# A change to a kernel

A Trainium2 kernel in Tile. Each change is traced through the code before it is run; then its result is given, and at the end why.

## The inputs

From the reference program:

~~~python
D_MODEL = 2048
BATCH = 1
SEQ = 512
DEPTH = 1
HEAD_DIM = 64
ATT_WIDTH = 1024
RWKV_WIDTH = 1024
MIX_WIDTH = ATT_WIDTH + RWKV_WIDTH
N_ATT_HEADS = ATT_WIDTH // HEAD_DIM
N_RWKV_HEADS = RWKV_WIDTH // HEAD_DIM
DIL_PATTERNS = ((128, 1), (512, 4), (2048, 16))
ATT_BLOCK = 128
ROPE_THETA = 10000.0
DECAY_LORA = 64
AAA_LORA = 64
GATE_LORA = 160
NORM_EPS = 1e-5
LNX_EPS = 64e-5
SHIFT_WIDTH = 3 * RWKV_WIDTH + DECAY_LORA + AAA_LORA + GATE_LORA
IN_WIDTH = 4 * ATT_WIDTH + SHIFT_WIDTH + RWKV_WIDTH
kernel_name = 'hymba_rwkv7_dilated_attention_hybrid'
_first_inputs = setup_inputs
_narrow_inputs = setup_inputs
~~~

The reference program's inputs, by name, type and shape:

~~~text
x: float32 [1, 512, 2048]
norm_g: float32 [1, 2048]
w_in: float32 [1, 2048, 8480]
shift_mu: float32 [1, 3360]
w0: float32 [1, 1024]
w2: float32 [1, 64, 1024]
a0: float32 [1, 1024]
a2: float32 [1, 64, 1024]
g2: float32 [1, 160, 1024]
k_k: float32 [1, 1024]
k_a: float32 [1, 1024]
r_k: float32 [1, 16, 64]
lnx_g: float32 [1, 1024]
lnx_b: float32 [1, 1024]
w_out: float32 [1, 2048, 2048]
final_g: float32 [2048]
~~~

## The kernel

This version passes the check below. Parts that the changes do not touch are left out, as marked.

~~~python
import math
from contextlib import ExitStack
import numpy as np
import concourse.bass as bass
import concourse.tile as tile
from concourse import mybir
from concourse.masks import make_identity
from concourse._compat import with_exitstack
F32 = mybir.dt.float32
F32R = mybir.dt.float32r
I32 = mybir.dt.int32
AF = mybir.ActivationFunctionType
ALU = mybir.AluOpType
AX = mybir.AxisListType
PSUM = bass.MemoryType.PSUM
DRAM = bass.MemoryType.DRAM
P = 128
T = 512
D = 2048
KT = D // P
NP = 8
C = 64
NCH = T // C
KAPPA = math.exp(-0.5)
EPS = 1e-5
LNX_EPS = 64e-5
VB = 352
PV = {}
_o = 0
for _n, _c in (("mu", 25), ("mu_gl", 2), ("w0", 8), ("a0", 8), ("k_k", 8), ("k_a", 8),
               ("r_k", 8), ("lnx_g", 8), ("lnx_b", 8), ("norm_g", 16)):
    PV[_n] = _o
    _o += _c
NPV = _o
@with_exitstack
def hymba_kernel(ctx: ExitStack, tc: tile.TileContext, xT, x, wa, wb, wo, pv, w2a2, g2, fg,
                 cst, rope, amask, bmask, out):
    nc = tc.nc
    ctx.enter_context(tc.manual_schedule())
    V, S, G, TE = nc.vector, nc.scalar, nc.gpsimd, nc.tensor
    hp = ctx.enter_context(tc.tile_pool(name="hp", bufs=1))
    cp = ctx.enter_context(tc.tile_pool(name="cp", bufs=1))
    wp = ctx.enter_context(tc.tile_pool(name="wp", bufs=3))
    kp = ctx.enter_context(tc.tile_pool(name="kp", bufs=1))
    sp = ctx.enter_context(tc.tile_pool(name="sp", bufs=4))
    pm = ctx.enter_context(tc.tile_pool(name="pm", bufs=4, space=PSUM))
    pp = ctx.enter_context(tc.tile_pool(name="pp", bufs=4, space=PSUM))
    dp = ctx.enter_context(tc.tile_pool(name="dp", bufs=1, space=DRAM))
    K2N, K4N, RAWN, AHEAD = 22, 8, 2, 2
    def k2(shape, name, dt=F32):
        return kp.tile(shape, dt, tag="k2", bufs=K2N, name=name)
    def k4(shape, name, dt=F32):
        return kp.tile(shape, dt, tag="k4", bufs=K4N, name=name)
    def ps(name, shape=(P, 512)):
        return pp.tile(list(shape), F32, tag="ps", name=name)
    def small(shape, name, bufs=12, dt=F32):
        return sp.tile(shape, dt, tag=f"s{shape[1]}", bufs=bufs, name=name)
    pvt = cp.tile([P, NPV], F32, name="pvt")
    nc.scalar.dma_start(pvt, pv)
    def col(n, i):
        return pvt[:, PV[n] + i:PV[n] + i + 1]
    csts = cp.tile([P, 386], F32, name="csts")
    nc.scalar.dma_start(csts, cst)
    ident = csts[:, 0:128]
    maskmq = csts[:, 128:256]
    bones = csts[:, 256:384]
    bmt = cp.tile([P, T], F32, name="bmt")
    nc.scalar.dma_start(bmt, bmask)
    dm = cp.tile([P, 256], F32, name="dm")
    nc.scalar.dma_start(dm, amask[:, 1280:1536])
    ones = cp.tile([P, P], F32, name="ones")
    V.memset(ones, 1.0)
    bonesr = cp.tile([P, P], F32R, name="bonesr")
    V.tensor_copy(bonesr, bones)
    hw0 = cp.tile([P, 16], F32, name="hw0")
    V.tensor_scalar(hw0, pvt[:, PV["w0"]:PV["w0"] + 16], 0.5, None, ALU.mult)
    hth, htl = [], []
    rstd = cp.tile([P, T], F32, name="rstd")
    rtok = cp.tile([P, 4], F32, name="rtok")
    kt_b, xt_b = [], []
    def prologue():
        acc = k2([P, T], "acc")
        feed.load(2)
        for k in range(KT):
            xk = k2([P, T], f"xk{k}")
            nc.sync.dma_start(xk, xT[k])
            if k == 0:
                feed.load(2)
            elif k in (6, 7):
                feed.load()
            hh = hp.tile([P, T], F32R, tag=f"hh{k}", name=f"hh{k}")
            hl = hp.tile([P, T], F32R, tag=f"hl{k}", name=f"hl{k}")
            S.activation(hh, xk, AF.Copy, scale=col("norm_g", k))
            V.scalar_tensor_tensor(hl, xk, col("norm_g", k), hh.bitcast(F32), ALU.mult, ALU.subtract)
            if k == 0:
                G.tensor_tensor(acc, xk, xk, ALU.mult)
                for _ in range(2):
                    feed.split(0)
                    feed.split(1)
            else:
                sq = k2([P, T], f"xsq{k}")
                S.activation(sq, xk, AF.Square)
                G.tensor_tensor(acc, acc, sq, ALU.add)
            if k in (8, 9):
                feed.split(0)
                feed.split(1)
                feed.load()
            hth.append(hh)
            htl.append(hl)
        start(rms(acc), 19.0)
        for i in range(2):
            kts = []
            for h in range(2):
                kt = cp.tile([P, NCH, C], F32, name=f"kt{i}{h}")
                G.tensor_copy(kt[H[h]], ident[H[h], H[h]][:, None, :].to_broadcast([64, NCH, C]))
                kts.append(kt)
            kt_b.append(kts)
            xt = cp.tile([P, NCH, C], F32, name=f"xtf{i}")
            G.memset(xt, 0.0)
            xt_b.append(xt)
    def rms(acc):
        pr = ps("pr")
        TE.matmul(pr, ones, acc, start=True, stop=True)
        V.tensor_scalar(rstd, pr, 1.0 / D, EPS, ALU.mult, ALU.add)
        prt = ps("prt")
        for t in range(4):
            TE.matmul(prt[:, t:t + 1], acc[:, t * P:(t + 1) * P], ones[:, 0:1], start=True, stop=True)
        V.tensor_scalar(rtok, prt[:, 0:4], 1.0 / D, EPS, ALU.mult, ALU.add)
        S.activation(rstd, rstd, AF.Sqrt)
        S.activation(rtok, rtok, AF.Sqrt)
        V.reciprocal(rstd, rstd)
        V.reciprocal(rtok, rtok)
        yield 0.9, 0.0
    chunks = []
    extra = {3}
    class Feeder:
        def __init__(self):
            self.loaded = self.split_done = self.taken = 0
            self.raw, self.hl = {}, {}
        def load(self, nparts=1):
            i = self.loaded
            if i >= len(chunks):
                return
            self.loaded += 1
            src, shape, name = chunks[i]
            n = shape[1] * shape[2]
            raw = wp.tile([P, 1024], F32, tag="raw", bufs=RAWN, name=f"raw{i}_{name}")
            dst = raw[:, :n].rearrange("p (a b) -> p a b", b=shape[2])
            w = shape[1] // nparts
            for a in range(0, shape[1], w):
                nc.sync.dma_start(dst[:, a:a + w, :], src[:, a:a + w, :])
            self.raw[i] = raw
        def split(self, part, nparts=2):
            i = self.split_done
            if i >= len(chunks) or i not in self.raw:
                return
            src, shape, name = chunks[i]
            n = shape[1] * shape[2]
            if part == 0:
                if i in extra:
                    self.hl[i] = (k4([P, 1024], f"whi{i}", F32R), k4([P, 1024], f"wlo{i}", F32R))
                else:
                    self.hl[i] = (wp.tile([P, 1024], F32R, tag="whi", name=f"whi{i}"),
                                  wp.tile([P, 1024], F32R, tag="wlo", name=f"wlo{i}"))
            hi, lo = self.hl[i]
            sl = slice(part * n // nparts, (part + 1) * n // nparts)
            raw = self.raw[i]
            S.activation(hi[:, sl], raw[:, sl], AF.Copy)
            V.tensor_tensor(lo[:, sl], raw[:, sl], hi[:, sl].bitcast(F32), ALU.subtract)
            if part == nparts - 1:
                self.split_done += 1
                del self.raw[i]
        def get(self):
            i = self.taken
            self.taken += 1
            src, shape, name = chunks[i]
            n = shape[1] * shape[2]
            hi, lo = self.hl.pop(i)
            return (hi[:, :n].rearrange("p (a b) -> p a b", b=shape[2]),
                    lo[:, :n].rearrange("p (a b) -> p a b", b=shape[2]))
        def tick(self, j):
            if self.split_done < self.taken + AHEAD or self.split_done in extra:
                if j in (1, 3):
                    self.split(j // 2)
            if j == 4 and self.loaded < self.split_done + RAWN:
                self.load()
    feed = Feeder()
    sides = []
    deferred = []
    def spend(us):
        for s_ in sides:
            s_[1] -= us
    def pump(us):
        spend(us)
        for s_ in list(sides):
            while s_[1] <= 0:
                try:
                    cost, wait = next(s_[0])
                except StopIteration:
                    sides.remove(s_)
                    break
                s_[1] = 0
                spend(cost)
                s_[1] = wait
    def start(gen, wait=0.0):
        sides.append([gen, wait])
    def after(n, fn):
        deferred.append([n, fn])
    def step(us):
        for d_ in list(deferred):
            d_[0] -= 1
            if d_[0] <= 0:
                deferred.remove(d_)
                d_[1]()
        pump(us)
    items = []
    def add_a(nt, name, fn):
        for kc in range(2):
            chunks.append((wa[nt, :, kc * 8:kc * 8 + 8, :], (P, 8, P), name))
        items.append(("a", name, fn))
    def add_aa(nts, names, fns):
        for kc in range(2):
            for nt, name in zip(nts, names):
                chunks.append((wa[nt, :, kc * 8:kc * 8 + 8, :], (P, 8, P), name))
        items.append(("aa", names, fns))
    def add_v(b, fn):
        for kc in range(8):
            chunks.append((wb[b, :, kc * 2:kc * 2 + 2, :], (P, 2, VB), f"v{b}"))
        items.append(("v", b, fn))
    def add_o(nb, fn):
        for kc in range(8):
            chunks.append((wo[nb, :, kc * 2:kc * 2 + 2, :], (P, 2, 512), f"o{nb}"))
        items.append(("o", nb, fn))
    def add_half(nb, half, fn, last):
        for kc in range(4):
            if last:
                extra.add(len(chunks))
            chunks.append((wo[nb, :, kc * 4:kc * 4 + 4, half * 256:half * 256 + 256], (P, 4, 256), f"o{nb}{half}"))
        items.append(("t" if last else "h", nb, fn))
    def add_call(fn):
        items.append(("c", None, fn))
    def run_main():
        for kind, name, fn in items:
            if kind == "c":
                fn()
            elif kind == "a":
                acc_ps = pm.tile([P, T], F32, tag="mm", name=f"mm_{name}")
                for kc in range(2):
                    hi, lo = feed.get()
                    for kk in range(8):
                        k = kc * 8 + kk
                        TE.matmul(acc_ps, hi[:, kk, :], hth[k], start=(k == 0), stop=False)
                        step(0.216)
                        TE.matmul(acc_ps, hi[:, kk, :], htl[k], start=False, stop=False)
                        step(0.216)
                        TE.matmul(acc_ps, lo[:, kk, :], hth[k], start=False, stop=(k == KT - 1))
                        feed.tick(kk)
                        step(0.216)
                after(2, lambda f=fn, a=acc_ps: f(a))
            elif kind == "aa":
                accs = [pm.tile([P, T], F32, tag="mm", name=f"mm_{nm}") for nm in name]
                for kc in range(2):
                    hl = [feed.get() for _ in name]
                    for kk in range(8):
                        k = kc * 8 + kk
                        for i, (hi, lo) in enumerate(hl):
                            TE.matmul(accs[i], hi[:, kk, :], hth[k], start=(k == 0), stop=False)
                            step(0.216)
                            TE.matmul(accs[i], hi[:, kk, :], htl[k], start=False, stop=False)
                            step(0.216)
                            TE.matmul(accs[i], lo[:, kk, :], hth[k], start=False, stop=(k == KT - 1))
                            feed.tick((2 * kk + i) % 8)
                            step(0.216)
                for i, f in enumerate(fn):
                    after(2 + 30 * i, lambda f=f, a=accs[i]: f(a))
            elif kind == "h":
                accs = [pm.tile([P, 256], F32, tag="mm", name=f"mh{t}") for t in range(4)]
                for kc in range(4):
                    hi, lo = feed.get()
                    for kk in range(4):
                        k = kc * 4 + kk
                        for t in range(4):
                            tsl = slice(t * P, (t + 1) * P)
                            TE.matmul(accs[t], mh[k][:, tsl], hi[:, kk, :], start=(k == 0), stop=False)
                            TE.matmul(accs[t], mh[k][:, tsl], lo[:, kk, :], start=False, stop=False)
                            step(0.216)
                            TE.matmul(accs[t], ml[k][:, tsl], hi[:, kk, :], start=False, stop=(k == KT - 1))
                            feed.tick((kk * 4 + t) % 8)
                            step(0.108)
                after(2, lambda f=fn, a=accs: f(a))
            elif kind == "t":
                hl = [feed.get() for _ in range(4)]
                for t in range(4):
                    tsl = slice(t * P, (t + 1) * P)
                    a = pp.tile([P, 256], F32, tag="ps", name=f"mt{t}")
                    for k in range(KT):
                        hi, lo = (w[:, k % 4, :] for w in hl[k // 4])
                        TE.matmul(a, mh[k][:, tsl], hi, start=(k == 0), stop=False)
                        TE.matmul(a, mh[k][:, tsl], lo, start=False, stop=False)
                        TE.matmul(a, ml[k][:, tsl], hi, start=False, stop=(k == KT - 1))
                        step(0.324)
                    fn(t, a)
            else:
                n = VB if kind == "v" else 512
                while deferred and kind == "v":
                    deferred.pop(0)[1]()
                pool, tag = (pp, "ps") if kind == "o" and name % 2 else (pm, "mm")
                acc_ps = [pool.tile([P, 512], F32, tag=tag, name=f"m{kind}{name}{t}") for t in range(4)]
                hs_, ls_ = (hth, htl) if kind == "v" else (mh, ml)
                for kc in range(8):
                    hi, lo = feed.get()
                    for kk in range(2):
                        k = kc * 2 + kk
                        for t in range(4):
                            o = acc_ps[t][:, 0:n]
                            tsl = slice(t * P, (t + 1) * P)
                            us = 0.216 * n / 512
                            TE.matmul(o, hs_[k][:, tsl], hi[:, kk, :], start=(k == 0), stop=False)
                            step(us)
                            TE.matmul(o, hs_[k][:, tsl], lo[:, kk, :], start=False, stop=False)
                            step(us)
                            TE.matmul(o, ls_[k][:, tsl], hi[:, kk, :], start=False, stop=(k == KT - 1))
                            feed.tick(kk * 4 + t)
                            step(us)
                after(2, lambda f=fn, a=acc_ps: f(a))
    def drain():
        while sides or deferred:
            step(1.0)
    def shift_evac(src, mu, name, rows=P, scaled=True):
        u = k2([P, T + 1], f"u_{name}")
        G.memset(u[:rows, 0:1], 0.0)
        if scaled:
            V.tensor_tensor(u[:rows, 1:T + 1], src, rstd[:rows], ALU.mult)
        else:
            S.copy(u[:rows, 1:T + 1], src)
        d = k2([P, T], f"d_{name}")
        G.tensor_tensor(d[:rows], u[:rows, 0:T], u[:rows, 1:T + 1], ALU.subtract)
        V.scalar_tensor_tensor(d[:rows], d[:rows], mu, u[:rows, 1:T + 1], ALU.mult, ALU.add)
        return d
    def flip_t(o, i, idn, row):
        if row == 0:
            TE.transpose(o, i, idn)
        else:
            TE.matmul(o, i, idn, start=True, stop=True)
    spill = {}
    def spill_out(key, t):
        d = dp.tile([P, T], F32, name=f"sp_{key}")
        nc.sync.dma_start(d, t)
        spill[key] = d
    H = [slice(0, 64), slice(64, 128)]
    state = {}
    scanned, solved = set(), set()
    def c3(t):
        return t.rearrange("p (c t) -> p c t", t=C)
    def hilo(src, name):
        hi = k2([P, T], f"h_{name}", F32R)
        lo = k2([P, T], f"l_{name}", F32R)
        S.activation(hi, src, AF.Copy)
        V.tensor_tensor(lo, src, hi.bitcast(F32), ALU.subtract)
        return hi, lo
    wsp = {}
    def wprep(p):
        pc = slice(p * P, (p + 1) * P)
        wst = cp.tile([P, 2, P], F32, tag="wst", bufs=1, name=f"wst{p}")
        for h in range(2):
            nc.sync.dma_start(wst[H[h]], w2a2[:, pc].rearrange("(j p) n -> p j n", j=2))
        yield 0.0, 5.0
        wsh = cp.tile([P, 2, P], F32R, tag="wsh", bufs=1, name=f"wsh{p}")
        wsl = cp.tile([P, 2, P], F32R, tag="wsl", bufs=1, name=f"wsl{p}")
        S.activation(wsh, wst, AF.Copy)
        yield 0.0, 1.0
        V.tensor_tensor(wsl, wst, wsh.bitcast(F32), ALU.subtract)
        wsp[p] = (wsh, wsl)
    def pre(p, r, k, v):
        kt, xt = kt_b[p % 2], xt_b[p % 2]
        wsh, wsl = wsp.pop(p)
        kk = k2([P, T], f"kk{p}")
        S.activation(kk, k, AF.Copy, scale=col("k_k", p))
        sq = k2([P, T], f"sq{p}")
        S.activation(sq, kk, AF.Square)
        yield 0.0, 1.5
        sqh, sql = hilo(sq, f"sq{p}")
        yield 0.0, 1.5
        pw = ps(f"pw{p}")
        TE.matmul(pw, wsh[:, 0, :], tws[0], start=True, stop=False)
        TE.matmul(pw, wsl[:, 0, :], tws[0], start=False, stop=True)
        sw = k2([P, T], f"sw{p}")
        S.activation(sw, pw, AF.Tanh, bias=hw0[:, p:p + 1], scale=0.5)
        V.tensor_scalar(sw, sw, 0.5, 0.5, ALU.mult, ALU.add)
        yield 0.43, 0.6
        pa = ps(f"pa{p}")
        TE.matmul(pa, wsh[:, 1, :], tws[1], start=True, stop=False)
        TE.matmul(pa, wsl[:, 1, :], tws[1], start=False, stop=True)
        a = k2([P, T], f"a{p}")
        S.activation(a, pa, AF.Tanh, bias=hw0[:, 8 + p:9 + p], scale=0.5)
        cum = k2([P, T], f"cum{p}")
        V.tensor_tensor_scan(cum, bmt, sw, 0.0, ALU.mult, ALU.add)
        V.tensor_scalar(a, a, 0.5, 0.5, ALU.mult, ALU.add)
        yield 0.43, 0.6
        pss = ps(f"pss{p}")
        TE.matmul(pss, bonesr, sqh, start=True, stop=False)
        TE.matmul(pss, bonesr, sql, start=False, stop=True)
        W = k2([P, NCH, C + 1], f"W{p}")
        G.memset(W[:, :, 0:1], 1.0)
        S.activation(W[:, :, 1:C + 1], c3(cum), AF.Exp, scale=-KAPPA)
        wi = k2([P, NCH, C], f"wi{p}")
        S.activation(wi, c3(cum), AF.Exp, scale=KAPPA)
        sss = k2([P, T], f"sss{p}")
        S.copy(sss, pss)
        yield 0.43, 0.6
        ssd = dp.tile([2, T], F32, name=f"ssd{p}")
        for h in range(2):
            nc.sync.dma_start(ssd[h:h + 1], sss[64 * h:64 * h + 1])
        ssb = sp.tile([P, 32], F32, tag="ssb", bufs=2, name=f"ssb{p}")
        for g in range(4):
            nc.sync.dma_start(ssb[32 * g:32 * g + 32, :], ssd.rearrange("h (b t) -> (h b) t", t=32))
        bt = k2([P, T], f"bt{p}")
        V.tensor_tensor(bt, kk, a, ALU.mult)
        while p >= 2 and p - 2 not in scanned:
            yield 0.0, 0.6
        wc = small([P, NCH], f"wc{p}")
        V.tensor_copy(wc[:, :, None], W[:, :, C:C + 1])
        F = [k4([P, NCH, P], f"F{h}_{p}") for h in range(2)]
# ... lines 424 to 428 left out
        yield 0.0, 1.3
        V.tensor_scalar(a, a, -1.0, col("k_a", p), ALU.add, ALU.mult)
        V.scalar_tensor_tensor(k, a, 1.0, k, ALU.add, ALU.mult)
        ktl = k2([P, T], f"ktl{p}")
        V.tensor_tensor(c3(ktl), c3(k), wi, ALU.mult)
        V.scalar_tensor_tensor(r, r, col("r_k", p), k, ALU.mult, ALU.mult)
        yield 0.0, 3.0
        rh, rl = hilo(r, f"rk{p}")
        yield 0.0, 1.0
        mq = k4([P, NCH, P], f"mq{p}")
        mb = maskmq[:, None, :].to_broadcast([P, 4, P])
        for q in range(2):
            g1 = ps(f"g1_{p}{q}", (P, 4, P))
            for c4 in range(4):
                c = 4 * q + c4
# ... lines 444 to 447 left out
        md = dp.tile([2, NCH, 2, 32, 32], F32, name=f"md{p}")
        for h in range(2):
            for b in range(2):
                r0 = 64 * h + 32 * b
                nc.sync.dma_start(md[h, :, b].rearrange("c s t -> s c t"), mq[r0:r0 + 32, :, 32 * b:32 * b + 32])
        Mp = k4([P, 32, 32], f"Mp{p}")
        for g in range(4):
            nc.sync.dma_start(Mp[32 * g:32 * g + 32], md.rearrange("h c b s t -> (h c b) s t"))
        start(subst(p, Mp, ssb, xt), 6.0)
        for q in range(2):
            g2_ = ps(f"g2_{p}{q}", (P, 4, P))
            for c4 in range(4):
                c = 4 * q + c4
# ... lines 461 to 465 left out
        A = [k2([P, NCH, C], f"A{h}_{p}") for h in range(2)]
        btok = k2([P, NCH, C], f"btok{p}")
        def tok(src, flip, name):
            t_ps = ps(name, (P, NCH, C))
            for c in range(NCH):
                for h in range(2):
                    ho = H[1 - h] if flip else H[h]
                    flip_t(t_ps[ho, c, :], src[H[h], c * C:(c + 1) * C], ident[H[h], H[h]], ho.start)
            return t_ps
        t_ps = tok(bt, False, f"tb{p}")
        S.copy(btok, t_ps)
        yield 0.8, 0.65
        t_ps = tok(ktl, True, f"tk{p}")
        for h in range(2):
            S.copy(kt[h][H[1 - h]], t_ps[H[1 - h]])
        yield 0.8, 0.65
        t_ps = tok(v, True, f"tv{p}")
# ... lines 483 to 485 left out
        yield 0.8, 0.65
        pb = ps(f"pb{p}")
        TE.matmul(pb, bonesr, rh, start=True, stop=False)
        TE.matmul(pb, bonesr, rl, start=False, stop=True)
        bn = k2([P, T], f"bn{p}")
        V.tensor_tensor(bn, pb, v, ALU.mult)
        state[p] = dict(F=F, mq=mq, A=A, btok=btok, kt=kt, xt=xt, wc=wc, bn=bn)
        yield 0.43, 0.0
    SUBX = 7.0
    def subst(p, Mp, ssb, xt):
        while p >= 1 and p - 1 not in solved:
            yield 0.0, 0.6
        rn2 = sp.tile([P, 32], F32, tag="rn2", bufs=2, name=f"rn2_{p}")
        V.tensor_scalar(rn2, ssb, 1e-24, None, ALU.max)
        V.reciprocal(rn2, rn2)
        V.tensor_tensor(Mp, Mp, rn2[:, None, :].to_broadcast([P, 32, 32]), ALU.mult)
        XT = sp.tile([P, 8, 32], F32, tag="XT", bufs=1, name=f"XT{p}")
        tmp = sp.tile([P, 8, 32], F32, tag="Xtmp", bufs=1, name=f"Xtmp{p}")
        V.tensor_tensor(XT, dm.rearrange("p (c t) -> p c t", t=32), rn2[:, None, :].to_broadcast([P, 8, 32]), ALU.mult)
        yield 0.0, 1.5
        for j in range(31):
            n = 31 - j
            G.tensor_tensor(tmp[:, :, j + 1:32], XT[:, :, j:j + 1].to_broadcast([P, 8, n]),
                            Mp[:, j, j + 1:32][:, None, :].to_broadcast([P, 8, n]), ALU.mult)
            G.tensor_tensor(XT[:, :, j + 1:32], XT[:, :, j + 1:32], tmp[:, :, j + 1:32], ALU.add)
            yield 0.0, SUB0 + SUB1 * n
        solved.add(p)
        xd = dp.tile([2, NCH, 2, 32, 32], F32, name=f"xd{p}")
        xdf = xd.rearrange("h c b s t -> (h c b) s t")
        for g in range(4):
            nc.sync.dma_start(xdf[:, 8 * g:8 * g + 8, :], XT[32 * g:32 * g + 32])
        for h in range(2):
            for b in range(2):
                r0 = 64 * h + 32 * b
                nc.sync.dma_start(xt[r0:r0 + 32, :, 32 * b:32 * b + 32], xd[h, :, b].rearrange("c s t -> s c t"))
        yield 0.0, SUBX
        start(scan(p))
    HOP, SUB0, SUB1 = 0.86, 0.40, 0.04
    def scan(p):
        while p not in state or (p >= 1 and p - 1 not in scanned):
            yield 0.0, 0.6
        st = state.pop(p)
        F, mq, A, btok, kt, xt, wc = (st[n] for n in ("F", "mq", "A", "btok", "kt", "xt", "wc"))
        xn = k2([P, T], f"xn{p}")
        V.transpose(xn, xt.rearrange("p c t -> p (c t)"))
        yield 0.0, 1.0
        zp = ps(f"zp{p}", (P, NCH, C))
        for c in range(NCH):
            for h in range(2):
# ... lines 535 to 541 left out
        for c in range(NCH):
            for h in range(2):
                r0 = 64 * h
                TE.matmul(zp[r0:r0 + 32, c, 32:64], zs[r0 + 32:r0 + 64, c, :], xt[r0 + 32:r0 + 64, c, 32:64],
                          start=True, stop=True)
        S.copy(xt[0:32, :, 32:64], zp[0:32, :, 32:64])
        V.tensor_copy(xt[64:96, :, 32:64], zp[64:96, :, 32:64])
        yield 1.0, 1.1
        Y = ps(f"Y{p}", (P, NCH, C))
        for c in range(NCH):
            sc = ps(f"sc{p}_{c}")
            for h in range(2):
                TE.matmul(sc[H[h], 0:64], F[h][:, c, 0:C], A[h][:, c, :], start=True, stop=True)
            R = small([P, C], f"R{p}_{c}", bufs=4)
            S.copy(R, sc[:, 0:64])
            yield 0.15, HOP + 0.2
            for h in range(2):
                TE.matmul(sc[H[h], 64:128], xt[H[h], c, :], R[H[h]], start=True, stop=True)
            U = small([P, C], f"U{p}_{c}", bufs=4)
            S.copy(U, sc[:, 64:128])
            for h in range(2):
                TE.matmul(Y[H[h], c, :], F[h][:, c, C:P], A[h][:, c, :], start=True, stop=False)
            if c < NCH - 1:
                for h in range(2):
                    TE.matmul(sc[H[h], 256:320], kt[h][:, c, :], A[h][:, c, :], start=True, stop=False)
            yield 0.45, HOP
            if c < NCH - 1:
                for h in range(2):
                    TE.matmul(sc[H[h], 256:320], btok[H[h], c, :], U[H[h]], start=False, stop=True)
                S.activation(A[0][H[0], c + 1, :], sc[H[0], 256:320], AF.Copy, scale=wc[H[0], c:c + 1])
                S.activation(A[1][H[1], c + 1, :], sc[H[1], 256:320], AF.Copy, scale=wc[H[1], c:c + 1])
            for h in range(2):
                TE.matmul(Y[H[h], c, :], mq[H[h], c, C:P], U[H[h]], start=False, stop=True)
            yield 0.45, HOP
        scanned.add(p)
        mean = small([P, NCH], f"mean{p}")
        V.tensor_reduce(mean, Y, AX.X, ALU.add)
        V.tensor_scalar(mean, mean, -1.0 / 64, None, ALU.mult)
        yc = k2([P, NCH, C], f"yc{p}")
        V.tensor_tensor(yc, Y, mean[:, :, None].to_broadcast([P, NCH, C]), ALU.add)
        ysq = k2([P, NCH, C], f"ysq{p}")
        S.activation(ysq, yc, AF.Square)
        yield 0.0, 1.9
        var = small([P, NCH], f"var{p}")
        V.tensor_reduce(var, ysq, AX.X, ALU.add)
        V.tensor_scalar(var, var, 1.0 / 64, LNX_EPS, ALU.mult, ALU.add)
        yield 0.0, 0.6
        rs = yield from rsqrt(var, f"gn{p}")
        V.tensor_tensor(yc, yc, rs[:, :, None].to_broadcast([P, NCH, C]), ALU.mult)
        yield 0.0, 9.0
        pt = ps(f"yT{p}", (P, NCH, C))
        for c in range(NCH):
            for h in range(2):
                flip_t(pt[H[h], c, :], yc[H[h], c, :], ident[H[h], H[h]], 64 * h)
        yb = k2([P, T], f"yb{p}")
        S.activation(yb, pt.rearrange("p c t -> p (c t)"), AF.Identity, bias=col("lnx_b", p), scale=col("lnx_g", p))
        G.tensor_tensor(yb, yb, st["bn"], ALU.add)
        yield 0.8, 2.5
        spill_out(f"y{p}", yb)
    def rsqrt(vv, name):
        n = vv.shape[1]
        t = small([P, n], f"rt_{name}")
        y = small([P, n], f"ry_{name}")
        V.tensor_scalar(t.bitcast(I32), vv.bitcast(I32), 1, None, ALU.logical_shift_right)
        V.tensor_scalar(y.bitcast(I32), t.bitcast(I32), -1.0, float(0x5F3759DF), ALU.mult, ALU.add)
        for _ in range(3):
            V.scalar_tensor_tensor(t, y, -0.5, y, ALU.mult, ALU.mult)
            V.tensor_tensor(t, t, vv, ALU.mult)
            V.scalar_tensor_tensor(y, t, 1.5, y, ALU.add, ALU.mult)
            yield 0.0, 0.7
        return y
    rp, am = [], []
    def att_consts():
        for i in range(2):
            c_ = k2([P, T], f"rope{i}")
            nc.sync.dma_start(c_, rope[i])
            G.tensor_tensor(c_, c_, rstd, ALU.mult)
            rp.append(c_)
        for i, (o_, n_) in enumerate(((0, 384), (384, 384), (768, 512))):
            m_ = k2([P, T], f"am{i}")
            nc.sync.dma_start(m_[:, 0:n_], amask[:, o_:o_ + n_])
            am.append(m_)
    def att_mask(t):
        return (am[0][:, 0:128], am[0][:, 128:384], am[1][:, 0:384], am[2])[t]
    vt = []
    glt = {}
    def v_alloc():
        for t in range(4):
            vt.append(k4([P, 3 * VB], f"vt{t}"))
    def v_evac(b, acc_ps):
        for t in range(4):
            dst = vt[t][:, b * VB:(b + 1) * VB]
            if t % 2:
                S.activation(dst, acc_ps[t][:, 0:VB], AF.Copy, scale=rtok[:, t:t + 1])
            else:
                V.tensor_scalar(dst, acc_ps[t][:, 0:VB], rtok[:, t:t + 1], None, ALU.mult)
        if b == 2:
            start(gl32(), 1.5)
    def sig(dst, src):
        S.activation(dst, src, AF.Tanh, scale=0.5)
        V.tensor_scalar(dst, dst, 0.5, 0.5, ALU.mult, ALU.add)
    def gl32():
        pg = ps("pg32")
        for t in range(4):
            TE.transpose(pg[0:32, t * P:(t + 1) * P], vt[t][:, 1024:1056], ident)
        d = shift_evac(pg[0:32], col("mu_gl", 1)[0:32], "gl32", rows=32, scaled=False)
        sig(d[0:32], d[0:32])
        yield 0.4, 6.0
        dup = k2([P, T], "dup32")
        for q in range(4):
            nc.sync.dma_start(dup[32 * q:32 * q + 32], d[0:32])
        yield 0.0, 3.0
        g = cp.tile([P, T], F32R, tag="ph", bufs=3, name="g32s")
# ... lines 655 to 657 left out
    def rope_evac(g, i, p_):
        j, half = divmod(i, 2)
        m = rots.setdefault((g, j), {})
        if half == 0:
            for n, rr in ((0, 0), (3, 1)):
                m[n] = k2([P, T], f"m{n}_{g}{j}")
                V.tensor_tensor(m[n], p_, rp[rr], ALU.mult)
        else:
            for n, rr in ((1, 1), (2, 0)):
                m[n] = k2([P, T], f"m{n}_{g}{j}")
                V.tensor_tensor(m[n], p_, rp[rr], ALU.mult)
            G.tensor_tensor(m[0], m[0], m[1], ALU.subtract)
            G.tensor_tensor(m[2], m[2], m[3], ALU.add)
            start(assemble(g, j, (m[0], m[2])), 3.5)
    pairs = {}
    def assemble(g, j, rot):
        nm = "qk"[j]
        raws = []
        for pr_ in range(2):
            raw_ = k2([P, T], f"{nm}a_{g}{pr_}")
            for h in range(2):
                for i in range(2):
                    s0 = 32 * (2 * pr_ + h)
                    d0 = 64 * h + 32 * i
                    nc.sync.dma_start(raw_[d0:d0 + 32, :], rot[i][s0:s0 + 32, :])
            raws.append(raw_)
        yield 0.0, 4.5
        for pr_ in range(2):
            hi = k2([P, T], f"{nm}h_{g}{pr_}", F32R)
            S.activation(hi, raws[pr_], AF.Copy)
            lo = k2([P, T], f"{nm}l_{g}{pr_}", F32R)
            V.tensor_tensor(lo, raws[pr_], hi.bitcast(F32), ALU.subtract)
            pairs.setdefault(2 * g + pr_, {}).update({(nm, 0): hi, (nm, 1): lo})
            yield 0.0, 1.0
        if j == 1:
            start(att(g))
    def att(g):
        units = [(2 * g + pr_, t) for pr_ in range(2) for t in range(4)]
        po, ssb_, pts = {}, {}, {}
        for u in range(len(units) + 2):
            cost = 0.0
            if u < len(units):
                pair, t = units[u]
                tl_ = pairs[pair]
                n = max(256, 128 * (t + 1))
                nv = 128 * (t + 1)
                tsl = slice(t * P, (t + 1) * P)
                for h in range(2):
                    sc = ps(f"s{pair}{h}{t}")
                    TE.matmul(sc[:, 0:n], tl_["q", 0][H[h], tsl], tl_["k", 0][H[h], 0:n], start=True, stop=False)
                    TE.matmul(sc[:, 0:n], tl_["q", 0][H[h], tsl], tl_["k", 1][H[h], 0:n], start=False, stop=False)
                    TE.matmul(sc[:, 0:n], tl_["q", 1][H[h], tsl], tl_["k", 0][H[h], 0:n], start=False, stop=True)
                    ss = k2([P, T], f"ss{pair}{h}{t}")
                    nm = small([P, 1], f"nm{pair}{h}{t}")
                    V.tensor_tensor_reduce(ss[:, 0:nv], sc[:, 0:nv], att_mask(t), -0.125, 3.0e38,
                                           ALU.add, ALU.min, accum_out=nm)
                    den = small([P, 1], f"den{pair}{h}{t}")
                    S.activation(ss[:, 0:nv], ss[:, 0:nv], AF.Exp, bias=nm, scale=-1.0, accum_out=den)
                    ssb_[u, h] = (ss, den)
                    cost += 3 * n * 0.00042
            if 1 <= u <= len(units):
                pair, t = units[u - 1]
                nv = 128 * (t + 1)
                for h in range(2):
                    ss, den = ssb_.pop((u - 1, h))
                    pt = ps(f"pt{pair}{h}{t}")
                    for j in range(t + 1):
                        TE.transpose(pt[:, j * P:(j + 1) * P], ss[:, j * P:(j + 1) * P], ident)
                    pts_ = k2([P, T], f"pts{pair}{h}{t}")
                    S.copy(pts_[:, 0:nv], pt[:, 0:nv])
                    pts[u - 1, h] = pts_
                    cost += 0.11 * (t + 1)
            if u >= 2:
                pair, t = units[u - 2]
                tsl = slice(t * P, (t + 1) * P)
                if t == 0:
                    po[pair] = pm.tile([P, T], F32, tag="mm", name=f"po{pair}")
# ... lines 735 to 759 left out
    def gl128_evac(p_):
        d = shift_evac(p_, col("mu_gl", 0), "gl128")
        sig(d, d)
        glt[0] = cp.tile([P, T], F32R, tag="ph", bufs=3, name="g128h")
        glt[1] = cp.tile([P, T], F32R, tag="ph", bufs=3, name="g128l")
        S.activation(glt[0], d, AF.Copy)
        V.tensor_tensor(glt[1], d, glt[0].bitcast(F32), ALU.subtract)
    mix = [None] * 16
    yl = {}
    def fetch_y(idx, key):
        y = k2([P, T], f"yl{idx}")
        nc.sync.dma_start(y, spill[key])
        yl[idx] = y
    def gate_g(p):
        pc = slice(p * P, (p + 1) * P)
        gw = cp.tile([P, 2, P], F32, tag="wst", bufs=1, name=f"gw{p}")
# ... lines 776 to 778 left out
        gh = cp.tile([P, 2, P], F32R, tag="wsh", bufs=1, name=f"gh{p}")
        gl = cp.tile([P, 2, P], F32R, tag="wsl", bufs=1, name=f"gl{p}")
# ... lines 781 to 799 left out
        S.activation(th, z, AF.Tanh, scale=0.5)
# ... lines 801 to 807 left out
    KO = list(range(8, 16)) + list(range(8))
    mh, ml = [], []
    def mix_split():
        for i, f in enumerate(KO):
            h_ = hp.tile([P, T], F32R, tag=f"hh{i}", name=f"mh{f}")
            l_ = hp.tile([P, T], F32R, tag=f"hl{i}", name=f"ml{f}")
            S.activation(h_, mix[f], AF.Copy)
            V.tensor_tensor(l_, mix[f], h_.bitcast(F32), ALU.subtract)
            mh.append(h_)
            ml.append(l_)
    fgt = []
    ssq = cp.tile([P, 4, 5], F32, name="ssq")
    yt = {}
    def residual(nb):
        for t in range(4):
            yt[t, nb] = k2([P, 512], f"y{nb}{t}")
            nc.sync.dma_start(yt[t, nb], x[t * P:(t + 1) * P, nb * 512:(nb + 1) * 512])
    def out_add(t, nb, sl, i, a):
        y = yt[t, nb][:, sl]
        V.tensor_tensor(y, y, a, ALU.add)
        S.activation(a, y, AF.Square, accum_out=ssq[:, t, i:i + 1])
        if i < 4:
            G.tensor_tensor(y, y, fgt[nb][:, sl], ALU.mult)
    def out_evac(nb, accs):
        for t in range(4):
            out_add(t, nb, slice(0, 512), nb, accs[t])
    def half_evac(accs):
        for t in range(4):
            out_add(t, 3, slice(0, 256), 3, accs[t])
# ... lines 837 to 858 left out
    def lora_evac(p_):
        t_ = shift_evac(p_, col("mu", 24), "lora")
        S.activation(t_[0:64], t_[0:64], AF.Tanh)
        start(lora_stack(t_), 1.0)
    def stack(dst, src, name, groups):
        hi = k2([P, T], f"hi_{name}", F32R)
        S.activation(hi, src, AF.Copy)
        for r0, r1, islo in groups:
            if islo:
                V.tensor_tensor(dst[r0:r1], src[r0:r1], hi[r0:r1].bitcast(F32), ALU.subtract)
            else:
                S.activation(dst[r0:r1], src[r0:r1], AF.Copy)
    def lora_stack(t_):
        dup = [k2([P, T], f"dup{j}") for j in range(2)]
        for j in range(2):
            for h in range(2):
                nc.sync.dma_start(dup[j][H[h]], t_[H[j]])
        yield 0.0, 3.0
        for j in range(2):
            tw = cp.tile([P, T], F32R, tag="ph", bufs=3, name=f"tws{j}")
            stack(tw, dup[j], f"tws{j}", ((0, 64, False), (64, 128, True)))
            tws.append(tw)
    def rkv_evac(p, which, mi, p_):
        rkv[p, which] = shift_evac(p_, col("mu", mi), f"{which}{p}")
        if which == "v":
            start(pre(p, rkv.pop((p, "r")), rkv.pop((p, "k")), rkv.pop((p, "v"))), 1.0)
# ... lines 885 to 891 left out
    NZ = 4
# ... lines 893 to 908 left out
    def pre_out():
        drain()
        for p in range(NZ):
            fetch_y(p, f"o{p}")
            mix[p] = yl.pop(p)
        mix_split()
        for nb in range(4):
            f_ = k2([P, 512], f"fg{nb}")
            nc.sync.dma_start(f_, fg[nb * 512:(nb + 1) * 512][None, :].to_broadcast([P, 512]))
            fgt.append(f_)
        residual(0)
# ... lines 920 to 928 left out
def _consts():
    i = np.arange(P)
    cst = np.zeros((P, 386), np.float32)
# ... lines 932 to 940 left out
    rope = np.stack([np.tile(np.cos(ang).T, (4, 1)), np.tile(np.sin(ang).T, (4, 1))]).astype(np.float32)
# ... lines 942 to 957 left out
def _layout(inp):
    f = {k: np.asarray(v) for k, v in inp.items()}
    A = 1024
# ... lines 961 to 989 left out
    def put(n, i, v):
        pv[:len(v), PV[n] + i] = v
# ... lines 992 to 1005 left out
    cst, rope, am, bm = _consts()
# ... lines 1007 to 1010 left out
def kernel(**inputs):
# ... lines 1012 to 1016 left out
    for name, a in arrs.items():
        arrays[f"in_{name}_dram"] = a
        args.append(nc.dram_tensor(f"in_{name}_dram", a.shape, mybir.dt.from_np(a.dtype), kind="ExternalInput").ap())
    args.append(nc.dram_tensor("out_0_dram", (T, D), F32, kind="ExternalOutput").ap())
# ... lines 1021 to 1025 left out
~~~

## The check

Each version is built for the chip and then run in the instruction-level simulator with its race detector on. The run must end, and the outputs must be finite and agree with the reference within bounds. A version can fail by a data race, a semaphore race, a deadlock, NaN or inf, wrong values, a read of memory that it has not written, or a refusal by the build. The simulator fills memory that was never written with NaN and refuses most reads of bytes that still belong to an earlier tile. Tile gives a tile its slot at its first write; tiles of one tag take their slots in the order in which the code first writes them, while other ready work may be reordered; a deadlock over slots is found when the kernel is built.

## Change 1, to the kernel above

~~~diff
--- before.py
+++ after.py
@@ -60,76 +60,94 @@
     def col(n, i):
         return pvt[:, PV[n] + i:PV[n] + i + 1]
     csts = cp.tile([P, 386], F32, name="csts")
-    nc.scalar.dma_start(csts, cst)
     ident = csts[:, 0:128]
     maskmq = csts[:, 128:256]
     bones = csts[:, 256:384]
     bmt = cp.tile([P, T], F32, name="bmt")
-    nc.scalar.dma_start(bmt, bmask)
     dm = cp.tile([P, 256], F32, name="dm")
-    nc.scalar.dma_start(dm, amask[:, 1280:1536])
     ones = cp.tile([P, P], F32, name="ones")
     V.memset(ones, 1.0)
     bonesr = cp.tile([P, P], F32R, name="bonesr")
-    V.tensor_copy(bonesr, bones)
     hw0 = cp.tile([P, 16], F32, name="hw0")
-    V.tensor_scalar(hw0, pvt[:, PV["w0"]:PV["w0"] + 16], 0.5, None, ALU.mult)
+    warm = cp.tile([P, 1], F32, name="warm")
+    S.activation(warm, ones[:, 0:1], AF.Tanh)
     hth, htl = [], []
     rstd = cp.tile([P, T], F32, name="rstd")
     rtok = cp.tile([P, 4], F32, name="rtok")
     kt_b, xt_b = [], []
     def prologue():
         acc = k2([P, T], "acc")
-        feed.load(2)
+        xs, sqs = [], []
+        def load_x(k):
+            xs.append(k2([P, T], f"xk{k}"))
+            nc.sync.dma_start(xs[k], xT[k])
+        def square(k):
+            if k == 0:
+                sqs.append(xs[0])
+                return
+            sq = k2([P, T], f"xsq{k}")
+            S.activation(sq, xs[k], AF.Square)
+            G.tensor_tensor(acc, acc, sq, ALU.add)
+        load_x(0)
+        feed.load(0, 2)
+        feed.load(1, 2)
+        load_x(1)
+        feed.load(0, 2)
+        feed.load(1, 2)
         for k in range(KT):
-            xk = k2([P, T], f"xk{k}")
-            nc.sync.dma_start(xk, xT[k])
-            if k == 0:
-                feed.load(2)
-            elif k in (6, 7):
+            if k >= 2:
+                load_x(k)
+            if k in (6, 7):
                 feed.load()
             hh = hp.tile([P, T], F32R, tag=f"hh{k}", name=f"hh{k}")
             hl = hp.tile([P, T], F32R, tag=f"hl{k}", name=f"hl{k}")
-            S.activation(hh, xk, AF.Copy, scale=col("norm_g", k))
-            V.scalar_tensor_tensor(hl, xk, col("norm_g", k), hh.bitcast(F32), ALU.mult, ALU.subtract)
+            S.activation(hh, xs[k], AF.Copy, scale=col("norm_g", k))
+            V.scalar_tensor_tensor(hl, xs[k], col("norm_g", k), hh.bitcast(F32), ALU.mult, ALU.subtract)
             if k == 0:
-                G.tensor_tensor(acc, xk, xk, ALU.mult)
-                for _ in range(2):
-                    feed.split(0)
-                    feed.split(1)
-            else:
-                sq = k2([P, T], f"xsq{k}")
-                S.activation(sq, xk, AF.Square)
-                G.tensor_tensor(acc, acc, sq, ALU.add)
+                G.tensor_tensor(acc, xs[0], xs[0], ALU.mult)
+            if k in (0, 2):
+                feed.split(k // 2, 2, 0)
+                feed.split(k // 2, 2, 1)
+            if k >= 1:
+                square(k)
             if k in (8, 9):
                 feed.split(0)
                 feed.split(1)
-                feed.load()
             hth.append(hh)
             htl.append(hl)
-        start(rms(acc), 19.0)
+        nc.sync.dma_start(csts, cst)
+        feed.load()
+        feed.load()
+        nc.sync.dma_start(bmt, bmask)
+        nc.sync.dma_start(dm, amask[:, 1280:1536])
+        start(rms(acc), 17.0)
         for i in range(2):
-            kts = []
+            xt_b.append(cp.tile([P, NCH, C], F32, name=f"xtf{i}"))
+            kt_b.append([cp.tile([P, NCH, C], F32, name=f"kt{i}{h}") for h in range(2)])
+        start(later(), 30.0)
+    def later():
+        V.tensor_copy(bonesr, bones)
+        V.tensor_scalar(hw0, pvt[:, PV["w0"]:PV["w0"] + 16], 0.5, None, ALU.mult)
+        for i in range(2):
+            G.memset(xt_b[i], 0.0)
             for h in range(2):
-                kt = cp.tile([P, NCH, C], F32, name=f"kt{i}{h}")
-                G.tensor_copy(kt[H[h]], ident[H[h], H[h]][:, None, :].to_broadcast([64, NCH, C]))
-                kts.append(kt)
-            kt_b.append(kts)
-            xt = cp.tile([P, NCH, C], F32, name=f"xtf{i}")
-            G.memset(xt, 0.0)
-            xt_b.append(xt)
+                G.tensor_copy(kt_b[i][h][H[h]], ident[H[h], H[h]][:, None, :].to_broadcast([64, NCH, C]))
+                yield 0.0, 2.0
     def rms(acc):
         pr = ps("pr")
-        TE.matmul(pr, ones, acc, start=True, stop=True)
-        V.tensor_scalar(rstd, pr, 1.0 / D, EPS, ALU.mult, ALU.add)
-        prt = ps("prt")
         for t in range(4):
-            TE.matmul(prt[:, t:t + 1], acc[:, t * P:(t + 1) * P], ones[:, 0:1], start=True, stop=True)
-        V.tensor_scalar(rtok, prt[:, 0:4], 1.0 / D, EPS, ALU.mult, ALU.add)
-        S.activation(rstd, rstd, AF.Sqrt)
-        S.activation(rtok, rtok, AF.Sqrt)
-        V.reciprocal(rstd, rstd)
-        V.reciprocal(rtok, rtok)
+            TE.matmul(pr[:, t:t + 1], acc[:, t * P:(t + 1) * P], ones[:, 0:1], start=True, stop=True)
+        ms = small([P, 4], "ms")
+        V.tensor_scalar(ms, pr[:, 0:4], 1.0 / D, EPS, ALU.mult, ALU.add)
+        rs = yield from rsqrt(ms, "in")
+        V.tensor_copy(rtok, rs)
+        dg = k2([P, T], "dg")
+        for t in range(4):
+            V.tensor_scalar(dg[:, t * P:(t + 1) * P], ident, rtok[:, t:t + 1], None, ALU.mult)
+        yield 0.0, 1.2
+        prb = ps("prb")
+        TE.matmul(prb, ones, dg, start=True, stop=True)
+        V.tensor_copy(rstd, prb)
         yield 0.9, 0.0
     chunks = []
     extra = {3}
@@ -137,21 +155,27 @@
         def __init__(self):
             self.loaded = self.split_done = self.taken = 0
             self.raw, self.hl = {}, {}
-        def load(self, nparts=1):
-            i = self.loaded
-            if i >= len(chunks):
-                return
-            self.loaded += 1
+        def load(self, i=None, nparts=1):
+            part = 0
+            if i is None:
+                i = self.loaded
+                if i >= len(chunks):
+                    return
+                self.loaded += 1
+            elif i in self.raw:
+                part = 1
+            else:
+                self.loaded += 1
             src, shape, name = chunks[i]
             n = shape[1] * shape[2]
-            raw = wp.tile([P, 1024], F32, tag="raw", bufs=RAWN, name=f"raw{i}_{name}")
+            raw = self.raw.get(i) if part else wp.tile([P, 1024], F32, tag="raw", bufs=RAWN, name=f"raw{i}_{name}")
             dst = raw[:, :n].rearrange("p (a b) -> p a b", b=shape[2])
             w = shape[1] // nparts
-            for a in range(0, shape[1], w):
-                nc.sync.dma_start(dst[:, a:a + w, :], src[:, a:a + w, :])
+            sl = slice(part * w, part * w + w)
+            nc.sync.dma_start(dst[:, sl, :], src[:, sl, :])
             self.raw[i] = raw
-        def split(self, part, nparts=2):
-            i = self.split_done
+        def split(self, part, nparts=2, i=None):
+            i = self.split_done if i is None else i
             if i >= len(chunks) or i not in self.raw:
                 return
             src, shape, name = chunks[i]
@@ -272,7 +296,7 @@
                             feed.tick((2 * kk + i) % 8)
                             step(0.216)
                 for i, f in enumerate(fn):
-                    after(2 + 30 * i, lambda f=f, a=accs[i]: f(a))
+                    after(24 + 20 * i, lambda f=f, a=accs[i]: f(a))
             elif kind == "h":
                 accs = [pm.tile([P, 256], F32, tag="mm", name=f"mh{t}") for t in range(4)]
                 for kc in range(4):
~~~

### Trace

1. The diff, hunk by hunk.
 - Setup: the scalar-queue loads of csts, bmt and dm go, as do the early writes of bonesr and hw0. `warm` [P,1] and a Tanh into it come in.
 - Prologue: xk loads go through `load_x`. Chunks 0 and 1 are loaded and split in halves. Chunks 4 and 5 load after the loop, around csts. bmt and dm load on sync.
 - kt/xt tiles are created in the prologue but written in `later()`, started with wait 30.0.
 - `rms` starts at 17.0 and uses `rsqrt`. It writes rtok first, then rstd through `dg` (k2) and `prb` (ps). New tag s4.
 - `Feeder.load(i, nparts)` and `split(part, nparts, i)` change signature.
 - The "aa" evacuations are deferred by 24 and 44 steps instead of 2 and 32.

2. Setup. `V.memset(ones, 1.0)` precedes `S.activation(warm, ones[:, 0:1], AF.Tanh)`, so the new read has a writer, and Tile orders the cross-engine dependency. The operands are SBUF fp32, legal on the Scalar engine. Nobody reads warm. pvt is still loaded before `col("norm_g", k)`. This closes.

3. Loads by hand.
 - `load(0, 2)`: i=0 is not in raw, so loaded=1, part=0, w=4, and the slice is 0:4 of raw0.
 - `load(1, 2)`: loaded=2, slice 0:4 of raw1.
 - Second `load(0, 2)`: 0 is in raw, part=1, slice 4:8, loaded unchanged.
 - Second `load(1, 2)`: the same for raw1.
 - A plain `load()` has nparts=1, w=shape[1], part=0, so it covers the whole chunk. For VB chunks w=2, again whole.
 Every byte of the halves is loaded.

4. Splits by hand. Are the positional arguments swapped? The signature is `split(self, part, nparts=2, i=None)`.
 - k=0: `split(0, 2, 0)` and `split(0, 2, 1)` allocate hl[0] and hl[1] and convert columns 0:512, which is exactly a-slices 0:4 of 128.
 - k=2: `k // 2` = 1, so part 1 of chunks 0 and 1 converts 512:1024. split_done becomes 2 and both raw entries are deleted.
 - k=6, 7: `load()` takes chunks 2 and 3 into the two raw slots, whose last readers were traced at k=2.
 - k=8: chunk 2 takes the third whi/wlo slot.
 - k=9: chunk 3 is in `extra` and goes to k4.
 - After the loop: chunks 4 and 5 reuse the raw slots; their readers are already traced.
 Final counters are loaded=6, split_done=4, taken=0, as in the old prologue. `tick` then sees 4 < 2+2 as false and 6 < 6 as false. No slot cycle appears.

5. acc and xk. `G.tensor_tensor(acc, xs[0], xs[0], ALU.mult)` at k=0 precedes `square(1)`. `square` runs for k=1 to 15, and its k=0 branch is dead. load_x indices are 0, 1, then k, so xs[k] exists when used. k2 first writes are now xk0, xk1, acc, and so on. With 22 slots, only acc lives through the loop. xk and xsq tiles are freed by operations traced a few lines later, so the wraparound waits only on earlier work.

6. rms arithmetic. The matmul gives pr[m,t] = sum over k of acc[k, 128t+m], the token sum. Four start=True groups write distinct columns of one bank, each being a single matmul. The Trainium skill's PSUM page says such a start clears the bits, not the data, so earlier columns survive. Only 0:4 is read. rsqrt with n=4 starts from the integer guess and does three Newton steps, close to fp32 accuracy. dg[p, 128t+j] is ident[p,j]*rtok[p,t]. With ones stationary, prb[m, 128t+j] = rtok[j,t] on every partition, which is the wanted rstd. N=512 fits one bank.

7. Does ident have a writer before dg? `nc.sync.dma_start(csts, cst)` is traced before `start(rms(acc), 17.0)`. maskmq, bmt and dm likewise have their DMAs in the prologue, ahead of pre and subst. This closes by trace order.

8. Is rstd written before its first reader? Chunk 3 as an extra points to an "aa" item first: 96 steps of 0.216, total 20.7.
 - rms wakes at step 79 (17.06).
 - Three 0.7 waits take 4 steps each, giving step 91, when rtok and dg are written.
 - The 1.2 wait takes 6 steps, giving step 97, when rstd is written.
 - The aa evacuations now fire 24 and 44 steps after the item, steps 120 and 140.
 shift_evac reads rstd 23 steps later. With the old delay of 2, the margin would have been one step; the change widens it. A call that reads rstd or a "v" item directly after the aa would be earlier, but the item list starts in unprinted lines 885-891 and is not guessed at.

9. mm slots. The two aa accumulators wait until steps 24 and 44 of the following item. An "a" item has 48 steps, so the peak within it is 3 of 4. The next item takes a slot with its predecessor's evacuation at step 2: no blockage. rkv reads need r and k before v; the 12-step shift stays within one item.

10. `later()` readers. bonesr and hw0 are written at 30.0, about step 139. Their reader `pre(p)` needs tws and r, k, v, so at least four 16-tile products: 192 steps, 41.5, plus its 1.0 wait. Side costs are subtracted from all waits alike, and `later` has the earlier deadline. hw0 is first read after two further 1.5 waits, bonesr later still. Both therefore precede.

11. kt and xt. `later` writes kt[H[h]] and zeroes xt over waits of 2.0: about 30, 32, 34 and 36. For i=0 the memset is at 30 and for i=1 at 34. pre(0) writes kt halves H[1-h] well after 41, and subst writes xt later. Would a late memset wipe solved blocks? The times say it comes first. The identity halves come from ident, loaded on sync; the shapes are as before. Bytes never overlap between the identity and transpose halves.

12. Space and legality. New are warm and twelve s4 slots of 16 bytes, under half a KiB with padding. GpSimd operands remain SBUF. V.tensor_copy(rstd, prb) and V.tensor_scalar(ms, pr) each take one PSUM input. dg and ones are both fp32 for the matmul.

13. Weighing. No definite fault follows from the printed lines. The riskiest new access is shift_evac's read of rstd, now written in stages; `after(24 + 20 * i, ...)` puts it behind the step-97 write. Next is pre's read of bonesr/hw0, closed by four products exceeding 30.0. Residual doubt lies in the hidden item list. The forecast is a pass.

Verdict before the run: it passes the check (chance of passing: 87 in 100).

### Result

The version passed the check.

## Why change 1 passed

A near version read memory that it had not written, or went out of bounds:

~~~text
RuntimeError: Attempt to read data for sbuf tensor rstd_91 (id: 14) accessed memory that's uninitialized
~~~

From that version to this one:

~~~diff
--- before.py
+++ after.py
@@ -121,5 +121,5 @@
         nc.sync.dma_start(bmt, bmask)
         nc.sync.dma_start(dm, amask[:, 1280:1536])
-        start(rms(acc), 19.0)
+        start(rms(acc), 17.0)
         for i in range(2):
             xt_b.append(cp.tile([P, NCH, C], F32, name=f"xtf{i}"))
@@ -297,5 +297,5 @@
                             step(0.216)
                 for i, f in enumerate(fn):
-                    after(2 + 30 * i, lambda f=f, a=accs[i]: f(a))
+                    after(24 + 20 * i, lambda f=f, a=accs[i]: f(a))
             elif kind == "h":
                 accs = [pm.tile([P, 256], F32, tag="mm", name=f"mh{t}") for t in range(4)]
~~~

The fragile spot is the first read of `rstd`. Its write moved from `rms`'s first resume to its last: the generator waits three times 0.7 in `rsqrt`, then 1.2, before `V.tensor_copy(rstd, prb)`. By the code, Tile sees accesses in the order Python issues them, so an evacuation called before that line reads bytes with no writer.

If the first item is a two-product "aa" (the list is not printed; `extra = {3}` fits it), it takes 96 steps of 0.216. In the near version 19.0 ends at step 88, the waits resume at 92, 96, 100 and 106, and `rstd` is written at 106. `after(2 + 30 * i, ...)` fires the first evacuation at 98. That is the message's uninitialised read of `rstd_91`; the reader is likely `V.tensor_tensor(u[:rows, 1:T + 1], src, rstd[:rows], ALU.mult)`, since the message names no instruction.

Here 17.0 ends at step 79, `rstd` is written at 97, and `after(24 + 20 * i, ...)` fires at 120 and 140, a margin of 23 steps. Not run: 19.0 with 24 would leave 14 steps, and 17.0 with 2 a single step. So the later evacuation gives most of the margin.

On a chip. No chip run of this version is shown, and a pass in the simulator leaves that open.

The trace in hindsight. The forecast was right, and step 8 decided it: its 79, 91, 97, 120 and 140 recount correctly, and its one-step margin for a delay of 2 holds.

Step 10 is false in "`later()` readers. bonesr and hw0 are written at 30.0, about step 139": `yield 0.9, 0.0` in `rms` also spends 0.9 of `later`'s wait, so they are written by step 135 at the latest. The order it needed still holds.

Steps 8, 9 and 10 rest on the unprinted item list. The pass settles that no reader of `rstd`, `bonesr` or `hw0` is issued before its writer in this list, and that the `mm` slots do not deadlock.

To carry over. When a generator that writes a shared tile gains `yield`s before the write, count the steps to its last resume, side costs included, and compare them with the first deferred reader's step.
